# A change to a kernel

A Trainium2 kernel in Tile. Each change is traced through the code before it is run; then its result is given, and at the end why.

## The inputs

From the reference program:

~~~python
D_MODEL = 1024
BATCH = 1
SEQ = 256
DEPTH = 2
CTX_LEN = 256
GRID_W = 64
HEAD_DIM = 64
ATTN_WIDTH = D_MODEL // 2
N_HEADS = ATTN_WIDTH // HEAD_DIM
N_KV_HEADS = N_HEADS // 4
WINDOW = 128
ATTN_BLOCK = 128
ROPE_BASE = 10000.0
POOL_WINDOWS = (2, 4, 8, 16)
POOL_WIDTH = D_MODEL // 4
POOL_GROUP = POOL_WIDTH // 4
RET_HEADS = 4
RET_WIDTH = D_MODEL // 4
RET_DV = RET_WIDTH // RET_HEADS
RET_DK = RET_DV // 2
RET_CHUNK = 128
MIX_WIDTH = ATTN_WIDTH + POOL_WIDTH + RET_WIDTH
IN_SPLITS = (ATTN_WIDTH, N_KV_HEADS * HEAD_DIM, N_KV_HEADS * HEAD_DIM, POOL_WIDTH,
             RET_HEADS * RET_DK, RET_HEADS * RET_DK, RET_WIDTH, RET_WIDTH)
IN_WIDTH = ATTN_WIDTH + 2 * N_KV_HEADS * HEAD_DIM + POOL_WIDTH + 2 * RET_HEADS * RET_DK + 2 * RET_WIDTH
FFN_DIM = ((8 * D_MODEL // 3 + 127) // 128) * 128
N_EXPERTS = 8
TOP_K = 2
LN_EPS = 1e-5
NEG_INF = -1e30
kernel_name = "hybrid_flow_block"
_drawn_inputs = setup_inputs
def setup_inputs(seed: int = 0) -> dict:
    key = jax.random.key(seed)
    ks = jax.random.split(key, 32)
    f32 = jnp.float32
    def nrm(k, shape, s):
        return jax.random.normal(k, shape, f32) * s
    beta = (8.0 * DEPTH) ** -0.25
    nd, nm = (DEPTH + 1) // 2, DEPTH // 2
    base_decay = jnp.log(1.0 - 2.0 ** (-5.0 - jnp.arange(RET_HEADS, dtype=f32)))
    D = D_MODEL
    return {
        "x": nrm(ks[0], (BATCH, SEQ, D), 1.0),
        "c": nrm(ks[1], (BATCH, D), 1.0),
        "ctx": nrm(ks[2], (BATCH, CTX_LEN, D), 1.0),
        "c_ctx": nrm(ks[3], (D,), 1.0),
        "w_mod": nrm(ks[4], (DEPTH, D, 6 * D), D ** -0.5),
        "b_mod": nrm(ks[5], (DEPTH, 6 * D), 0.02),
        "w_in": nrm(ks[6], (DEPTH, D, IN_WIDTH), D ** -0.5),
        "attn_sink": nrm(ks[7], (DEPTH, N_HEADS), 0.5),
        "pool_w": nrm(ks[8], (DEPTH, len(POOL_WINDOWS), POOL_GROUP, POOL_GROUP), POOL_GROUP ** -0.5),
        "pool_scale": 1.0 + nrm(ks[9], (DEPTH, POOL_WIDTH), 0.1),
        "ret_log_decay_fwd": base_decay[None, :] * jnp.exp(nrm(ks[10], (DEPTH, RET_HEADS), 0.1)),
        "ret_log_decay_bwd": base_decay[None, :] * jnp.exp(nrm(ks[11], (DEPTH, RET_HEADS), 0.1)),
        "w_out": nrm(ks[12], (DEPTH, MIX_WIDTH, D), beta * MIX_WIDTH ** -0.5),
        "ln1_g": 1.0 + nrm(ks[13], (DEPTH, D), 0.02),
        "ln1_b": nrm(ks[14], (DEPTH, D), 0.02),
        "ln2_g": 1.0 + nrm(ks[15], (DEPTH, D), 0.02),
        "ln2_b": nrm(ks[16], (DEPTH, D), 0.02),
        "ffn_w_gate": nrm(ks[17], (nd, D, FFN_DIM), D ** -0.5),
        "ffn_w_up": nrm(ks[18], (nd, D, FFN_DIM), D ** -0.5),
        "ffn_w_down": nrm(ks[19], (nd, FFN_DIM, D), beta * FFN_DIM ** -0.5),
        "moe_router": nrm(ks[20], (nm, D, N_EXPERTS), D ** -0.5),
        "moe_w_gate": nrm(ks[21], (nm, N_EXPERTS, D, FFN_DIM), D ** -0.5),
        "moe_w_up": nrm(ks[22], (nm, N_EXPERTS, D, FFN_DIM), D ** -0.5),
        "moe_w_down": nrm(ks[23], (nm, N_EXPERTS, FFN_DIM, D), beta * FFN_DIM ** -0.5),
    }
def setup_inputs(seed=0):
    import zlib
    import numpy as np
    out = dict(_drawn_inputs(seed))
    spreads = {}
    factors = {'attn_sink': 64.0, 'pool_scale': 3.067, 'ret_log_decay_bwd': 2.844}
    for name, (base, spread) in spreads.items():
        noise = np.random.default_rng([zlib.crc32(name.encode()), seed]).standard_normal(out[name].shape)
        drawn = base * np.exp(spread * noise) if base else spread * noise
        out[name] = __import__('jax').numpy.asarray(drawn.astype(out[name].dtype))
    for name, factor in factors.items():
        out[name] = (out[name] * factor).astype(out[name].dtype)
    return out
~~~

## The kernel

This version passes the check below. Parts that the changes do not touch are left out, as marked.

~~~python
import math
from contextlib import ExitStack
from itertools import chain
import numpy as np
import concourse.bass as bass
import concourse.tile as tile
from concourse import mybir
from concourse.bass import ds
import concourse._compat as _compat
def _warn_once_fixed(msg, *args, **kwargs):
    pass
_compat.warn_once_per_call_stack = _warn_once_fixed
# ... lines 13 to 17 left out
OP = mybir.AluOpType
AX = mybir.AxisListType
ET = mybir.EngineType
PSUM = bass.MemoryType.PSUM
D = 1024
T = 256
NT = 512
L = 2
KT = 8
FT = 22
E = 8
HD = 64
# ... lines 30 to 43 left out
def _constants():
# ... lines 45 to 65 left out
    for m in range(128):
        d = m % HD
        pos = (t // 64 if d < HD // 2 else t % 64).astype(np.float32)
# ... lines 69 to 78 left out
    put("before", np.where(p[:, None] < p[None, :], 1.0, 0.0))
    put("ones", 1.0)
    put("slots", np.arange(128)[None, :])
# ... lines 82 to 88 stand in the diff
def _band():
    a = np.zeros((T, 4, T), np.float32)
    for g, w in enumerate(WINDOWS):
# ... lines 92 to 99 left out
def prep(x, c, ctx, c_ctx, w_mod, b_mod, w_in, attn_sink, pool_w, pool_scale, ret_log_decay_fwd,
# ... lines 101 to 122 left out
    rows = np.concatenate([np.concatenate(q), a(512, 1024)])
# ... lines 124 to 127 left out
    vec = []
# ... lines 129 to 160 left out
        self.on = True
# ... lines 162 to 167 left out
    def after(self, ap, write, eng=None):
        lo, hi, p = self.span(ap)
        t = 0.0
        for l, h, q, w, e, end in self.seen.get(ap.name, ()):
# ... lines 172 to 227 left out
        self.eng, self.name, self.pace = eng, name, pace
# ... lines 229 to 237 left out
    live = [[g, ()] for g in streams]
# ... lines 239 to 273 left out
def run(gen):
    for _ in gen:
        pass
def build(tc, a, dbg=None):
    nc = tc.nc
    pace = Pace()
    V, S, G, P, Y = (Engine(e, n, pace) for e, n in
                     ((nc.vector, "V"), (nc.scalar, "S"), (nc.gpsimd, "G"), (nc.tensor, "P"), (nc.sync, "D")))
    es = ExitStack()
    con = es.enter_context(tc.tile_pool(name="con", bufs=1))
    banks = ExitStack()
    scope = {"ps": banks.enter_context(tc.tile_pool(name="ps", bufs=8, space=PSUM))}
    es.enter_context(tc.manual_schedule())
    def bank(name="b"):
# ... lines 288 to 296 left out
    XT = con.tile([128, KT, NT], F32, name="XT")
# ... lines 298 to 304 left out
    MOD = [con.tile([128, 48, 2], F32, name=f"MOD{l}") for l in range(L)]
    NSINK = con.tile([128, L, 8], F32, name="NSINK")
    CNTI = con.tile([128, 4, E], I32, name="CNTI")
    RAW = [con.tile([128, 2048], F32, name=f"raw{i}") for i in range(2)]
# ... lines 309 to 313 left out
    def vec(l, off, n):
        return VEC[:, l * _VL + off:l * _VL + off + n]
# ... lines 316 to 322 left out
        P.matmul(out, lhsT=sh, rhs=mh, start=start, stop=False)
        P.matmul(out, lhsT=sh, rhs=ml, start=False, stop=False)
        P.matmul(out, lhsT=sl, rhs=mh, start=False, stop=stop)
# ... lines 326 to 336 left out
    order = weave([a["wib"][0, i] for i in range(4)], mods(0, 1) + mods(0, 2), WEAVE0)
# ... lines 338 to 343 left out
    pos = {"load": 0, "split": 0, "use": 0, "w": 0, "piece": 0, "held": False}
    slots = {}
# ... lines 346 to 372 left out
    def pump(ahead=1):
# ... lines 374 to 391 left out
    def turn(kind):
        i = pos["use"]
        return i < len(order) and order[i][0] == kind
# ... lines 395 to 410 left out
    def gemv(l, p, late=None):
# ... lines 412 to 429 left out
        V.tensor_tensor(MOD[l][:, 16 * p:16 * p + 16].rearrange("p (j t) i -> p j t i", j=4),
                        tv[:, :, :, 0:2],
                        vec(l, 16 * p, 16).rearrange("p (j t) -> p j t", j=4)[:, :, :, None].to_broadcast([128, 4, 4, 2]),
                        OP.add)
        yield ()
# ... lines 435 to 442 stand in the diff
        sh, sc = (MOD[l][:, 8 * c:8 * c + 8] for c in ((0, 1) if which == 1 else (3, 4)))
        g2 = con.tile([128, KT, 2], F32, name=f"G{l}{which}")
        b2 = con.tile([128, KT, 2], F32, name=f"B{l}{which}")
        V.tensor_scalar(g2, sc, 1.0, None, op0=OP.add)
        V.tensor_tensor(b2, g2, b[:, :, None].to_broadcast([128, KT, 2]), OP.mult)
# ... lines 448 to 454 left out
        V.tensor_scalar(ag, vec(l, o, 8), ALPHA, None, op0=OP.mult)
        V.tensor_scalar(ab, vec(l, o + 8, 8), ALPHA, None, op0=OP.mult)
        return ag, ab
    def residual(l, chunk, f, b, h):
        s = tokens(h)
        V.scalar_tensor_tensor(XT[:, f, s], b, MOD[l][:, 8 * chunk + f, h:h + 1], XT[:, f, s], op0=OP.mult, op1=OP.add)
    def stats(k, h, st):
# ... lines 462 to 465 left out
        else:
            G.tensor_tensor(sq, XT[:, k, s], XT[:, k, s], OP.mult)
        yield (sq,)
        j = k % 2
        P.matmul(st[32 * j:32 * j + 32, :T], lhsT=ones32, rhs=XT[:, k, s], start=k < 2, stop=k >= KT - 2)
        P.matmul(st[64 + 32 * j:96 + 32 * j, :T], lhsT=ones32, rhs=sq, start=k < 2, stop=k >= KT - 2)
# ... lines 472 to 478 stand in the diff
        V.tensor_scalar(w[:, :, h:], w[:, :, h:], 0.0, None, op0=OP.max)
        S.activation(w[:, :, h:], w[:, :, h:], AF.Sqrt, bias=eps)
        V.reciprocal(w[:, :, h:], w[:, :, h:])
        V.tensor_tensor(w[:, :, :h], m_, w[:, :, h:], OP.mult)
# ... lines 483 to 498 left out
    def warm(func):
        S.activation(dummy, eps, func)
    def norm(st, out):
        s = half("ssb")
        S.activation(s, st[:, :T], AF.Copy)
        yield (s,)
# ... lines 505 to 511 stand in the diff
        out.append((rm[:, :T], rm[:, T:]))
        yield ()
    def apply_norm(k, h, nm):
        xk = XT[:, k:k + 2, tokens(h)]
        rs, mr = (x[:, None, :].to_broadcast([128, 2, T]) for x in nm)
        V.tensor_tensor(xk, xk, rs, OP.mult)
        V.tensor_tensor(xk, xk, mr, OP.subtract)
    def keep(k, h, ag, ab):
        xk = XT[:, k, tokens(h)]
        S.activation(xk, xk, AF.Identity, bias=ab[:, k:k + 1], scale=ag[:, k:k + 1])
    def modulate(k, h, gb, slot=None):
        pair = con.tile([128, 2, T], F32, name="pair", tag=f"pair{h if slot is None else slot}", bufs=1)
        for i in range(2):
            S.activation(pair[:, i], XT[:, k + i, tokens(h)], AF.Identity, scale=gb[0][:, k + i, h:h + 1],
                         bias=gb[1][:, k + i, h:h + 1])
# ... lines 527 to 541 left out
    def open_mixer(l):
        M = ExitStack()
        at = M.enter_context(tc.tile_pool(name=f"at{l}", bufs=1))
        scope["tmp"] = M.enter_context(tc.tile_pool(name=f"tm{l}", bufs=8 - l))
# ... lines 546 to 552 left out
        l, at = t["l"], t["at"]
# ... lines 554 to 594 left out
        return all(x in t["have"] for x in n)
# ... lines 596 to 638 left out
        l, at = t["l"], t["at"]
# ... lines 640 to 643 left out
        sb, pe_, nms = {}, {}, {}
# ... lines 645 to 753 left out
        l, at = t["l"], t["at"]
# ... lines 755 to 758 left out
        red = at.tile([128, 8 - 4 * l, 4], F32, name="hred")
# ... lines 760 to 805 left out
        sp = spread(red, 4, outs)
# ... lines 807 to 824 left out
        parts = [(n, st) for st in range(2 - t["l"]) for n in "pra"]
# ... lines 826 to 878 left out
    at = t0["at"]
# ... lines 880 to 930 left out
    accs = [bank() for _ in range(6)]
# ... lines 932 to 1025 left out
    sts, done = [None, None], [0, 0]
# ... lines 1027 to 1031 left out
    scope["tmp"] = Fs.enter_context(tc.tile_pool(name="tmf", bufs=4))
    def norm_and_feed(h, sts, gb):
        nms = []
# ... lines 1035 to 1046 left out
    def gate_up(w, bs, h, n):
        for i in range(2):
            for k in range(KT):
                c = slice(256 * k + 128 * i, 256 * k + 128 * i + 128)
                s = slice(T * h, T * h + n)
                if i == 0 and k % 2 == 0:
                    yield (HL[:, k:k + 2, s],)
                mm3(bs[i][:, s], w[0][:, c], w[1][:, c], HH[:, k, s], HL[:, k, s], k == 0, k == KT - 1)
            yield ()
    ws, bs = [], []
# ... lines 1057 to 1096 left out
    def down(out, m, f, w, s):
        c = slice(1024 * (f % 2) + 128 * m, 1024 * (f % 2) + 128 * m + 128)
        h1, h0 = hs[f]
        mm3(out, w[0][:, c], w[1][:, c], h1[:, s], h0[:, s], f in (0, FL), f in (FL - 1, FT - 1))
# ... lines 1101 to 1103 left out
        bs = [bank() for _ in range(KT)]
# ... lines 1105 to 1131 left out
    sts, done = [None, None], [0, 0]
    accs = []
# ... lines 1134 to 1144 left out
        accs.extend(bank() for _ in range(3))
# ... lines 1146 to 1160 left out
        nms = []
# ... lines 1162 to 1171 left out
    RGU = []
# ... lines 1173 to 1175 left out
        RGU.append(rg.enter_context(tc.tile_pool(name="rg", bufs=1)).tile([128, 4096], F32, name="rgu0"))
# ... lines 1177 to 1184 left out
    YT = XT[:, :, T:]
# ... lines 1186 to 1225 left out
    wr = Bx.enter_context(tc.tile_pool(name="wr", bufs=1))
    RGU.insert(0, wr.tile([128, 4096], F32, name="rgu1"))
    AHEAD = [[wr.tile([128, 2048], F32, name=f"p{u}{i}", tag=f"g{3 * u - 6 + i}") for i in range(3)] for u in (2, 3)]
    RD = RAW
    rt = Bx.enter_context(tc.tile_pool(name="rt", bufs=1))
    FC = FT // 2
    NU = E * FC
    eid = [None] * E
    stream = {}
# ... lines 1235 to 1243 left out
    def load_gu(u):
        if u < NU:
            for c in ((slice(0, 2048), slice(2048, 4096)) if u == NU - 1 else (slice(0, 4096),)):
                Y.dma_start(RGU[u % 2][:, c], src_of(u)[:, c])
    def load_d(u):
        if u < NU:
            Y.dma_start(RD[u % 2], src_of(u)[:, 4096:])
# ... lines 1251 to 1269 left out
    def split_g(u, i, parts=1):
        if u < NU:
            q = (2 * part.get(u, u) + i) % 3
            n = 2048 // parts
            for j in range(parts):
                c = slice(n * j, n * j + n)
                split(RGU[u % 2][:, 2048 * i:2048 * i + 2048][:, c], GHI[q][:, c], GLO[q][:, c])
                yield ("rest",)
            if i == 1 and not stream:
                load_gu(u + 2)
    def split_d(u, parts=1, eng=None):
        if u < NU:
            n = 2048 // parts
            for j in range(parts):
                c = slice(n * j, n * j + n)
                split(RD[u % 2][:, c], DHI[u % 2][:, c], DLO[u % 2][:, c], eng)
                yield ("rest",)
            load_d(u + 2)
    load_first(1, d=False)
    Dp.close()
    sp = Dp.enter_context(tc.tile_pool(name="sp", bufs=1, side="right"))
    SP = sp.tile([128, 3072], F32R, name="SP")
    BEFORE, ONES = SP[:, 0:128], SP[:, 128:256]
    V.tensor_copy(BEFORE, cst("before"))
# ... lines 1294 to 1297 left out
    sts, done = [None, None], [0, 0]
    nms = []
# ... lines 1300 to 1315 left out
    def normed():
        yield from sums(0, sts, done)
        yield from norm(sts[0], nms)
# ... lines 1319 to 1321 left out
    def by_token():
# ... lines 1323 to 1345 left out
        LG = rt.tile([128, 2, E], F32, name="LG")
# ... lines 1347 to 1350 left out
    def to_tokens():
        yield from normed()
        yield from by_token()
    merge(pace, pump, to_tokens(), last_out())
    AHEAD.append([con.tile([128, 2048], F32, name=f"p4{i}", tag=t) for i, t in enumerate(("wh0", "wl0", "wh1"))])
    load_first(4)
    LG = box["LG"]
    pace.on = False
# ... lines 1359 to 1361 left out
    def rank(dst, v, n, tmp):
        sh = [128, n, 8, 8]
        gt, eq = (x[:, :64 * n].rearrange("p (n e j) -> p n e j", e=8, j=8) for x in tmp)
        vj = v[:, :, None, :].to_broadcast(sh)
        ve = v[:, :, :, None].to_broadcast(sh)
        V.tensor_tensor(gt, vj, ve, OP.is_gt)
        V.tensor_tensor(eq, vj, ve, OP.is_equal)
# ... lines 1369 to 1379 stand in the diff
    b = bank()
    P.matmul(b[:, :E], lhsT=BEFORE, rhs=SELR[:, 0], start=True, stop=True)
    P.matmul(b[:, E:3 * E], lhsT=ONES, rhs=SELR[:, 0:1].to_broadcast([128, 2, E]), start=True, stop=False)
    P.matmul(b[:, E:2 * E], lhsT=BEFORE, rhs=SELR[:, 1], start=False, stop=False)
    P.matmul(b[:, 2 * E:3 * E], lhsT=ONES, rhs=SELR[:, 1], start=False, stop=True)
# ... lines 1385 to 1388 left out
    OS = [sp.tile([128, T], F32R, name=f"os{i}") for i in range(3)]
# ... lines 1390 to 1392 left out
    HT = [SP[:, 2048 + 512 * i:2560 + 512 * i].rearrange("p (v n) -> p v n", v=2) for i in range(2)]
    OGS = sp.tile([128, 2, 2, 128], F32R, name="og")
    OG = [OGS[:, :, n] for n in range(2)]
    XE = [XE2[:, 0], XE2[:, 1], XE3]
    YE = XE3.rearrange("p k v q -> p (k v q)").rearrange("p (j v n) -> p j v n", j=2, v=2)
    banks.close()
# ... lines 1399 to 1420 stand in the diff
                for v, src in ((0, TH), (1, TL)):
# ... lines 1422 to 1432 stand in the diff
            P.matmul(bb[0][:, 128 * i:128 * i + 128], lhsT=og[:, i], rhs=IDR, start=True, stop=True)
        V.tensor_copy(OS[x], bb[0])
        for i in range(2):
            P.matmul(bb[1][:, 0:2], lhsT=og[:, i], rhs=gates[:, i], start=i == 0, stop=i == 1)
        V.tensor_copy(GS[x][:, 0:2], bb[1][:, 0:2])
        V.tensor_tensor(GS[x][:, 2:3], GS[x][:, 0:1], GS[x][:, 1:2], OP.add)
        yield
    def halves(*bs):
        return lambda i: (bs[i % len(bs)][:, :T], bs[i % len(bs)][:, T:], bs[i % len(bs)])
    def gate_up(u, x, ks, b=None):
        if b is None:
            b = BK[4 + 2 * (u % 2)]
        for k in ks:
            q = (2 * part.get(u, u) + k // 4) % 3
            c = slice(512 * (k % 4), 512 * (k % 4) + 512)
            mm3(b, XE[x][:, k, 0], XE[x][:, k, 1], GHI[q][:, c], GLO[q][:, c], k == 0, k == KT - 1)
    def swi(u):
        b = BK[4 + 2 * (u % 2)]
        h = HX[2 * (u % 2)]
        S.activation(h, b[:, :256], AF.Silu)
        V.tensor_tensor(h, h, b[:, 256:], OP.mult)
    def flips(u):
        b = BK[4 + 2 * (u % 2)]
        h = HX[2 * (u % 2)]
        for i in range(2):
            P.transpose(b[:, 128 * i:128 * i + 128], h[:, 128 * i:128 * i + 128], IDENT)
        ht = HT[count["ht"] % 2]
        count["ht"] += 1
        split(b[:, :256], ht[:, 0], ht[:, 1])
        return ht
    def accs(s):
        return BK[2 * (s % 2):2 * (s % 2) + 2]
    def down_to(acc, w, ht, c):
        for kk in range(2):
            for hf in range(2):
                sl = slice(1024 * kk + 512 * hf, 1024 * kk + 512 * hf + 512)
                mm3(acc[hf], ht[:, 0, 128 * kk:128 * kk + 128], ht[:, 1, 128 * kk:128 * kk + 128],
                    DHI[w][:, sl], DLO[w][:, sl], c == 0 and kk == 0, c == FC - 1 and kk == 1)
    def down_e(u, ht):
        s, c = divmod(u, FC)
        down_to(accs(s), u % 2, ht, c)
    def weighted(acc, x, ye=None):
        if ye is None:
            ye = YE[:, count["ye"] % 2]
            count["ye"] += 1
# ... lines 1478 to 1483 stand in the diff
        for j, (b_, x, hf) in enumerate(todo):
            ye = yes[j]
            for k2 in range(2):
                b = bs[k2]
                for kk in range(2):
                    k = 2 * k2 + kk
# ... lines 1490 to 1571 stand in the diff
            self.parts = 128 // m
            self.nk = KT // self.parts
            self.h, self.ht = h[:, :T // self.parts], ht[:, :2 * m]
        def gate_up(self, gu, ks, b):
            m, n = self.m, self.parts
            b = b[:, :NT // n].rearrange("p (i n) -> p i n", i=2)
            for k in ks:
                w = gu[k // 4][:, 512 * (k % 4):512 * (k % 4) + 512].rearrange("p (i h n) -> p h i n", i=2, h=n)
                for j in range(n):
                    P.matmul(b[m * j:m * j + m], lhsT=self.xs(k)[:, :m], rhs=w[:, j], start=k == 0, stop=k == KT - 1)
        def swish(self, b):
            n = T // self.parts
            S.activation(self.h, b[:, :n], AF.Silu)
            V.tensor_tensor(self.h, self.h, b[:, n:2 * n], OP.mult)
        def turn(self, b):
# ... lines 1587 to 1597 left out
        def down(self, rows, c):
            m, n = self.m, self.parts
            w = min(D // n, 512)
            for kk in range(2):
                for o in range(0, D, w):
# ... lines 1603 to 1612 stand in the diff
        ye = XE2[:, 0].rearrange("p k v q -> p (k v q)")[:, 1024:].rearrange("p (v n) -> p v n", v=2)
        follow = REPEAT if again else FOLLOW
        def out(u):
            f.down(first_d(u), u)
# ... lines 1617 to 1655 left out
    def beside_first(m):
        area = halves(BK[0], BK[1])
# ... lines 1658 to 1660 left out
        og = SP[:, 2048:2688].rearrange("p (i q) -> p i q", i=2)
        for i in range(2):
            for j, (s, w) in enumerate(((1, 128), (1, 128), (2, 64))):
                V.tensor_scalar(og[:, i, 128 * j:128 * j + w], cst("slots")[:, :w], 128.0 * (j % 2) + 1.0, pos_of(s)[:, i],
                                op0=OP.add, op1=OP.is_equal)
        yield
        for k in range(KT):
            for v, src in ((0, TH), (1, TL)):
                for i in range(2):
                    P.matmul(BK[v][:, :320], lhsT=src[:, i, 128 * k:128 * k + 128], rhs=og[:, i], start=i == 0, stop=i == 1)
                for j, x in enumerate((XE[1][:, k, v], XE3[:, k, v], XS[:, k, v])):
# ... lines 1672 to 1674 left out
                    else:
                        S.activation(x, o, AF.Copy)
            yield
        for j in range(2):
            yield from gather_out(1 + j, og[:, :, 128 * j:128 * j + 128], gates_of(1), area(0))
# ... lines 1680 to 1689 stand in the diff
                            cst("slots")[:, None, :m].to_broadcast([128, 128 // m, m]), 1.0, pos[:, i], op0=OP.add,
                            op1=OP.is_equal)
    def gather_few(area, m):
        for k2 in range(KT // 2):
            b = area(k2)
            for kk in range(2):
                for v, src in ((0, TH), (1, TL)):
                    for i in range(2):
                        k = 2 * k2 + kk
                        P.matmul(b[:, 128 * kk + 64 * v:128 * kk + 64 * v + m], lhsT=src[:, i, 128 * k:128 * k + 128],
# ... lines 1700 to 1706 stand in the diff
        n = 1 + len(few)
        units = []
        for c in range(FC):
            units.append((0, c))
            units += [(1 + i // FC, i % FC) for i in range(len(few) * c, len(few) * c + len(few))]
        stream.update({u0 + i: (([s] + few)[j], c) for i, (j, c) in enumerate(units)})
        end = u0 + len(units)
        part.update({u0 + n * c: u0 + c for c in range(FC)})
        nxt = s + 1 + len(few)
        x = nxt % 2
        side = []
        def swish(b, h):
            w = h.shape[1]
            S.activation(h, b[:, :w], AF.Silu)
            V.tensor_tensor(h, h, b[:, w:2 * w], OP.mult)
# ... lines 1722 to 1731 left out
        def few_in(u, ks):
            f.gate_up((RGU[u % 2][:, :2048], RGU[u % 2][:, 2048:]), ks, BK[4])
            if ks[-1] == KT - 1:
                load_gu(u + 2)
                f.swish(BK[4])
# ... lines 1737 to 1743 stand in the diff
                yield
                for j in range(0, parts, 2):
# ... lines 1746 to 1769 stand in the diff
                    for i in range(2):
                        P.matmul(b[:, v], lhsT=src[:, i, 128 * k:128 * k + 128], rhs=OGS[:, i], start=i == 0, stop=i == 1)
                S.activation(XE3[:, k], b[:, :, 1], AF.Copy)
                xk = XL[k // 4][:, k % 4, :m]
                V.tensor_copy(xk, b[:, 0, 0, :m])
                V.tensor_tensor(xk, xk, b[:, 1, 0, :m], OP.add)
# ... lines 1776 to 1782 stand in the diff
            if side:
                try:
# ... lines 1785 to 1793 stand in the diff
            for xe, b, _ in here:
                gate_up(u, xe, range(0, 4), b)
            few_in(u + 1, range(0, KT))
            if len(few) == 2 and c == FC // 2:
                from_stash(m)
            for xe, b, _ in here:
                if xe == 2:
                    f.turn(BK[4][:, T:])
                gate_up(u, xe, range(4, 8), b)
                swish(b, HX[1 + xe])
# ... lines 1804 to 1818 stand in the diff
            down_to(HEAVY[0][2], u % 2, hts[0], c)
# ... lines 1820 to 1826 stand in the diff
                side.append(gather_few(lambda i: BK[6 + i % 2][:, :T], m))
            if c < FC - 1:
                run(split_g(u + n, 1, 2))
# ... lines 1830 to 1871 stand in the diff
    IDR = sp.tile([128, 128], F32R, name="IDR")
    def pos_of(s):
        return (POSN if s == 0 else POSM)[:, :, s:s + 1]
    def gates_of(s):
        return GH[:, :, s]
# ... lines 1877 to 1882 left out
    turn = rt.tile([128, E], F32, name="turn")
    BP = rt.tile([128, 6, E], F32, name="BP")
    many = rt.tile([128, E], F32, name="many")
    few = rt.tile([128, 1], F32, name="few")
# ... lines 1887 to 1892 left out
        V.tensor_tensor(CNT[:, 0], NAT[:, 4], cst("first"), OP.add)
# ... lines 1894 to 1937 left out
    def tokens_of(s):
        return nc.values_load(C0[0:1, 0:1] if s == 0 else CNTI[0:1, 0, s:s + 1], engines=mybir.ALL_ENGINES,
                              min_val=0, max_val=T)
    number = {0: tokens_of(0)}
# ... lines 1942 to 1956 left out
    for s in range(1, E):
        eid[s] = nc.values_load(CNTI[0:1, 1, s:s + 1], engines=[ET.SP], min_val=0, max_val=E - 1)
    for s in (1, 3, 5):
        for i in range(2):
            lookup[FC * s + 1 + i] = nc.values_load(CNTI[0:1, 2 + i, s:s + 1], engines=[ET.SP], min_val=0, max_val=NU - 1)
# ... lines 1962 to 2008 stand in the diff
def kernel(**inputs):
    import concourse.bacc as _bacc
    from concourse.bass_utils import run_bass_kernel_spmd as _run
# ... lines 2012 to 2023 left out
~~~

## The check

Each version is built for the chip and then run in the instruction-level simulator with its race detector on. The run must end, and the outputs must be finite and agree with the reference within bounds. A version can fail by a data race, a semaphore race, a deadlock, NaN or inf, wrong values, a read of memory that it has not written, or a refusal by the build. The simulator fills memory that was never written with NaN and refuses most reads of bytes that still belong to an earlier tile. Tile gives a tile its slot at its first write; tiles of one tag take their slots in the order in which the code first writes them, while other ready work may be reordered; a deadlock over slots is found when the kernel is built. The race detector takes semaphore waits and drains, with what follows from them, as order. Queue order serves between TensorE's matmuls and transposes, except in the row-tile case below; on another engine it does not order a compute instruction's write after an earlier compute instruction's read, whatever the distance. It also counts as data races, when nothing orders them, two engines on one PSUM bank and 32-partition quadrant, reads included; two matmuls from different row tiles of one tiling mode into one bank and quadrant; and two Pool instructions in which different Q7 cores both read or both write the same 16 partitions, the cores being counted from each operand's start partition. A wait on an engine's compute instruction covers its earlier compute instructions. Most reads of SBUF or PSUM bytes last written under another tensor's name are refused, padding included.

## Change 1, to the kernel above

~~~diff
--- before.py
+++ after.py
@@ -82,7 +82,7 @@
     e = np.arange(8)
     put("eless", (e[None, :] < e[:, None]).astype(np.float32).reshape(1, 64))
     put("eidx", e[None, :])
-    order = np.array([[0, 1, 2, 3, 4, 5, 6, 7], [0, 1, 7, 6, 2, 3, 4, 5], [0, 1, 7, 2, 6, 3, 4, 5], [0, 1, 7, 2, 6, 3, 5, 4]])
+    order = np.array([[0, 1, 2, 3, 4, 5, 6, 7], [0, 1, 7, 6, 4, 2, 3, 5], [0, 1, 7, 2, 6, 3, 4, 5], [0, 1, 7, 2, 6, 3, 5, 4]])
     put("order", np.diff(order, axis=0, prepend=0).reshape(1, 32))
     put("first", np.where(e == 0, 1024.0, 0.0)[None, :])
     return ca, cb, cc
@@ -435,8 +435,14 @@
     def gemvs(l, *ps_, late=None):
         for p in ps_:
             yield from gemv(l, p, late if p == ps_[-1] else None)
+    fixed = {}
+    def scratch(shape, name, tag):
+        if tag in fixed:
+            fixed[tag].reverse()
+            return fixed[tag][0]
+        return con.tile(shape, F32, name=name, tag=tag, bufs=2)
     def half(name):
-        return con.tile([128, T], F32, name=name, tag="half", bufs=2)
+        return scratch([128, T], name, "half")
     def tmp(name):
         return scope["tmp"].tile([128, NT], F32, name=name, tag="w")
     def scales(l, which, g=None, b=None):
@@ -472,7 +478,7 @@
     def spread(red, n, outs):
         h = n // 2
         nt = red.shape[1]
-        w = con.tile([128, nt, n], F32, name="w", tag=f"sp{n}", bufs=2)
+        w = scratch([128, nt, n], "w", f"sp{n}")
         m_, q_ = red[:, :, :h], red[:, :, h:]
         V.tensor_tensor(w[:, :, :h], m_, m_, OP.mult)
         V.tensor_tensor(w[:, :, h:], q_, w[:, :, :h], OP.subtract)
@@ -505,7 +511,7 @@
         b = bank()
         for j in range(2):
             P.transpose(b[:, 128 * j:128 * j + 128], s[:, 128 * j:128 * j + 128], IDENT)
-        red = con.tile([128, 2, 2], F32, name="red", tag="red", bufs=2)
+        red = scratch([128, 2, 2], "red", "red")
         V.reduce_sum(red, b[:, :T].rearrange("p (j v h r) -> p j v h r", v=2, h=2, r=32)[:, :, :, :, 0], axis=AX.X)
         rm = bank()
         yield from spread(red, 2, [(rm[:, :T], rm[:, T:])])
@@ -1369,11 +1375,15 @@
         V.tensor_tensor(eq, eq, ex("eless")[:, None].to_broadcast(sh), OP.mult)
         V.tensor_tensor(gt, gt, eq, OP.add)
         V.reduce_sum(dst, gt, axis=AX.X)
+    KEPT = [half("kept") for _ in range(2)]
+    fixed.update(half=KEPT[:], **{t: [scratch([128, 2, 2], "s", t) for _ in range(2)] for t in ("red", "sp2")})
+    for t in fixed["red"] + fixed["sp2"]:
+        G.memset(t, 0.0)
     SEL = rt.tile([128, 2, E], F32, name="SEL")
     SELR = rt.tile([128, 2, E], F32R, name="SELR")
     NAT = rt.tile([128, 6, E], F32, name="NAT")
     C0 = con.tile([128, 1], I32, name="C0")
-    rank(SEL, LG, 2, (half("gt"), half("eq")))
+    rank(SEL, LG, 2, KEPT)
     V.tensor_scalar(SELR, SEL, 2.0, None, op0=OP.is_lt)
     SEL = SELR.bitcast(F32)
     box["lo"]()
@@ -1399,22 +1409,25 @@
     ps8 = Bx.enter_context(tc.tile_pool(name="ps8", bufs=1, space=PSUM))
     BK = [ps8.tile([128, 512], F32, name=f"bk{i}") for i in range(8)]
     count = {"ye": 0, "ht": 0}
-    KEPT = [half("kept") for _ in range(2)]
     HX = [t[:, i] for t in (con.tile([128, 2, T], F32, name="hx", tag=f"pair{j}", bufs=1) for j in range(2)) for i in range(2)]
     def one_hot(n, pos, og=None):
         og = OG[n] if og is None else og
         for i in range(2):
             V.tensor_scalar(og[:, i], cst("slots"), 128.0 * n + 1.0, pos[:, i], op0=OP.add, op1=OP.is_equal)
         return og
-    def gather(n, pos, gates, x, area):
-        if n == 0:
-            one_hot(n, pos)
-            yield
-        yield from gather_in(n, x, area)
-        yield from gather_out(x, OG[n], gates, area(KT // 2))
-    def gather_in(n, x, area, ks=range(KT // 2)):
-        og = OG[n]
-        for k2 in ks:
+    def gather(s, few, area):
+        one_hot_of(s, few)
+        yield
+        yield from gather_in(s % 2, area)
+        yield from gather_out(s % 2, OG[0], gates_of(s), area(KT // 2))
+    def one_hot_of(s, few):
+        if few:
+            one_hot_few(pos_of(s), 64)
+        else:
+            one_hot(0, pos_of(s))
+    def gather_in(x, area):
+        og = OG[0]
+        for k2 in range(KT // 2):
             bb = area(k2)
             for kk in range(2):
                 k = 2 * k2 + kk
@@ -1422,11 +1435,7 @@
                     for i in range(2):
                         P.matmul(bb[kk][:, 128 * v:128 * v + 128], lhsT=src[:, i, 128 * k:128 * k + 128],
                                  rhs=og[:, i], start=i == 0, stop=i == 1)
-            if len(bb) == 3:
-                S.activation(XE[x][:, 2 * k2:2 * k2 + 2], bb[2].rearrange("p (k v q) -> p k v q", k=2, v=2), AF.Copy)
-            else:
-                for kk in range(2):
-                    S.activation(XE[x][:, 2 * k2 + kk], bb[kk].rearrange("p (v q) -> p v q", v=2), AF.Copy)
+            S.activation(XE[x][:, 2 * k2:2 * k2 + 2], bb[2].rearrange("p (k v q) -> p k v q", k=2, v=2), AF.Copy)
             yield
     def gather_out(x, og, gates, bb):
         for i in range(2):
@@ -1478,6 +1487,13 @@
         S.activation(ye[:, 0], acc, AF.Copy, scale=GS[x][:, 2:3])
         V.scalar_tensor_tensor(ye[:, 1], acc, GS[x][:, 2:3], ye[:, 0].bitcast(F32), op0=OP.mult, op1=OP.subtract)
         return ye
+    def add_rows(k, b, last):
+        if last:
+            for kk in range(2):
+                residual(1, 5, k + kk, b[:, T * kk:T * kk + T], 0)
+            done[0] += 2
+        else:
+            V.tensor_tensor(YT[:, k:k + 2], YT[:, k:k + 2], b.rearrange("p (k t) -> p k t", k=2), OP.add)
     def scatter_of(todo, bs, last=False):
         yes = [weighted(b, x) for b, x, hf in todo[:2]]
         yield
@@ -1490,82 +1506,32 @@
                     for v in range(2):
                         P.matmul(b[:, T * kk:T * kk + T], lhsT=ye[:, v, 128 * k:128 * k + 128], rhs=OS[x],
                                  start=v == 0, stop=v == 1)
-                if last:
-                    for kk in range(2):
-                        residual(1, 5, 4 * hf + 2 * k2 + kk, b[:, T * kk:T * kk + T], 0)
-                    done[0] += 2
-                else:
-                    yv = YT[:, 4 * hf + 2 * k2:4 * hf + 2 * k2 + 2]
-                    V.tensor_tensor(yv, yv, b.rearrange("p (k t) -> p k t", k=2), OP.add)
+                add_rows(4 * hf + 2 * k2, b, last)
                 if k2 == 1 and j + 2 < len(todo):
                     yes.append(weighted(*todo[j + 2][:2]))
                 yield
-    def scatter(s):
-        return scatter_of([(b, s % 2, hf) for hf, b in enumerate(accs(s))], (BK[5], BK[7]), s + 1 == E)
-    def drain(s):
-        u = FC * s + FC - 1
-        x = (s + 1) % 2
-        run(split_g(u + 1, 0, 2))
-        swi(u)
-        gate_up(u + 1, x, range(0, 4))
-        run(split_g(u + 1, 1, 2))
-        ht = flips(u)
-        gate_up(u + 1, x, range(4, 6))
-        down_e(u, ht)
-        sc = scatter(s)
-        next(sc)
-        gate_up(u + 1, x, range(6, 8))
-        run(sc)
-        swi(u + 1)
-        run(split_g(u + 2, 0, 2))
-        run(split_d(u + 1))
-    def segment(places):
-        side = []
-        first, last = places[0], places[-1]
-        def aside(c):
-            if side:
-                try:
-                    next(side[0])
-                    if c >= 9:
-                        run(side[0])
-                except StopIteration:
-                    side.pop(0)
-        for s in places:
-            x = s % 2
-            for c in range(FC):
-                u = FC * s + c
-                if s == first and c == 0:
-                    if s == 1:
-                        run(split_g(u, 0, 2))
-                        gate_up(u, x, range(0, 4))
-                        run(split_g(u, 1, 2))
-                        gate_up(u, x, range(4, 8))
-                        run(split_d(u, 2))
-                    continue
-                if s > first or c > 1 or s == 1:
-                    run(split_g(u, 0, 2))
-                    swi(u - 1)
-                gate_up(u, x, range(0, 4))
-                run(split_g(u, 1, 2))
-                rows = split_d(u, 2)
-                next(rows)
-                ht = flips(u - 1)
-                aside(c)
-                gate_up(u, x, range(4, 8))
-                run(rows)
-                down_e(u - 1, ht)
-                if c == 0:
-                    side.append(scatter(s - 1))
-                if c == 2 and s + 1 < E:
-                    side.append(gather(0, pos_of(s + 1), gates_of(s + 1), (s + 1) % 2, halves(BK[5], BK[7])))
-                if c == 7 and s + 1 == E:
-                    for f in range(KT):
-                        G.tensor_scalar(YT[:, f], YT[:, f], MOD[1][:, 40 + f, 0:1], None, op0=OP.mult)
-                        G.tensor_tensor(XT[:, f, :T], XT[:, f, :T], YT[:, f], OP.add)
-        for g in side:
-            run(g)
-        if last + 1 < E:
-            drain(last)
+    def finish(act, turn, outer, scatter):
+        nms.clear()
+        sts[:], done[:] = [None, None], [0, 0]
+        spare = [BK[4], BK[6]]
+        scope["bank"] = lambda: spare[0] if spare.reverse() is None else None
+        def last_rows_out():
+            act()
+            turn()
+            warm(AF.Sqrt)
+            outer()
+            for _ in scatter():
+                yield ()
+        pace.on = True
+        merge(pace, pump, normed(), last_rows_out())
+        pace.on = False
+        del scope["bank"]
+        OUT = RGU[NU % 2][:, :KT * T].rearrange("p (k t) -> p k t", k=KT)
+        for k in range(0, KT, 2):
+            apply_norm(k, 0, nms[0])
+            for i in (k, k + 1):
+                S.activation(OUT[:, i], XT[:, i, :T], AF.Identity, bias=vec(1, 72 + i, 1), scale=vec(1, 64 + i, 1))
+            nc.sync.dma_start(a["out"][:, k:k + 2], OUT[:, k:k + 2])
     class Few:
         def __init__(self, m, xs, h, ht, outs):
             self.m, self.xs, self.outs = m, xs, outs
@@ -1603,10 +1569,20 @@
                     j = o * n // D
                     P.matmul(self.outs[o // w if n == 1 else 0][m * j:m * j + m, :w], lhsT=self.ht[:, m * kk:m * kk + m],
                              rhs=rows[:, D * kk + o:D * kk + o + w], start=c == 0 and kk == 0, stop=c == FC - 1 and kk == 1)
-        def to_tokens(self, ye, j, c, b):
+        def to_tokens(self, ye, j, c, b, x=0):
             p = slice(self.m * j, self.m * j + self.m)
             for v in range(2):
-                P.matmul(b, lhsT=ye[p, v, 128 * c:128 * c + 128], rhs=OS[0][p], start=v == 0, stop=v == 1)
+                P.matmul(b, lhsT=ye[p, v, 128 * c:128 * c + 128], rhs=OS[x][p], start=v == 0, stop=v == 1)
+        def scatter(self, acc, x, bs, last):
+            ye = weighted(acc[:, :D // self.parts], x)
+            yield
+            for k2 in range(KT // 2):
+                b = bs[k2 % 2]
+                for kk in range(2):
+                    j, c = divmod(2 * k2 + kk, self.nk)
+                    self.to_tokens(ye, j, c, b[:, T * kk:T * kk + T], x)
+                add_rows(2 * k2, b, last)
+                yield
     def first_place(m, again, side):
         f = Few(m, lambda k: HX[k // 2][:, 128 * (k % 2):128 * (k % 2) + 128], sil.rearrange("p k n -> p (k n)"), KEPT[0],
                 BK[2:4])
@@ -1680,10 +1656,83 @@
     XS = XE2[:, 0].rearrange("p k v q -> p (k v q)")[:, :1024].rearrange("p (k v q) -> p k v q", k=KT, v=2)
     XL = [HX[1].rearrange("p (k q) -> p k q", q=64), sil.rearrange("p k n -> p (k n)").rearrange("p (k q) -> p k q", q=64)]
     HEAVY = ((1, BK[6], BK[0:2]), (2, BK[7], BK[2:4]))
-    def from_stash(m):
+    def from_stash(m, xs=XS):
         for i in range(2):
             k4 = slice(4 * i, 4 * i + 4)
-            V.tensor_tensor(XL[i][..., :m], XS[:, k4, 0, :m].bitcast(F32), XS[:, k4, 1, :m].bitcast(F32), OP.add)
+            V.tensor_tensor(XL[i][..., :m], xs[:, k4, 0, :m].bitcast(F32), xs[:, k4, 1, :m].bitcast(F32), OP.add)
+    def places(todo, side):
+        kinds = dict(todo)
+        before = []
+        def few_of(u):
+            return Few(64, lambda k: XL[k // 4][:, k % 4], HX[2 * (u % 2)], HX[2 * (u % 2)][:, 128:], accs(u // FC)[:1])
+        def bank_of(u):
+            return BK[4 + 2 * (u % 2)]
+        def inner(u, ks):
+            if kinds[u // FC]:
+                few_of(u).gate_up((RGU[u % 2][:, :2048], RGU[u % 2][:, 2048:]), ks, bank_of(u))
+            else:
+                gate_up(u, (u // FC) % 2, ks)
+        def act(u):
+            if kinds[u // FC]:
+                few_of(u).swish(bank_of(u))
+            else:
+                swi(u)
+        def turn(u):
+            if kinds[u // FC]:
+                few_of(u).turn(bank_of(u)[:, T:])
+            else:
+                before.append(flips(u))
+        def outer(u):
+            s, c = divmod(u, FC)
+            if kinds[s]:
+                few_of(u).down(RD[u % 2], c)
+                load_d(u + 2)
+            else:
+                down_to(accs(s), u % 2, before.pop(), c)
+        def scatter(s):
+            last = s + 1 == E
+            if kinds[s]:
+                return few_of(FC * s).scatter(accs(s)[0], s % 2, (BK[5], BK[7]), last)
+            return scatter_of([(b, s % 2, hf) for hf, b in enumerate(accs(s))], (BK[5], BK[7]), last)
+        def aside(n):
+            for _ in range(n):
+                while side and next(side[0], side) is side:
+                    side.pop(0)
+        u0 = FC * todo[0][0]
+        for s, few in todo:
+            for c in range(FC):
+                u = FC * s + c
+                if few and c == 0:
+                    from_stash(64, XE[s % 2])
+                if not few:
+                    run(split_g(u, 0, 2))
+                if u > u0:
+                    act(u - 1)
+                inner(u, range(0, 4))
+                if not few:
+                    run(split_g(u, 1, 2))
+                    rows = split_d(u, 2)
+                    next(rows)
+                if u > u0:
+                    turn(u - 1)
+                aside(2 if c < 9 else 8)
+                inner(u, range(4, 8))
+                if not few:
+                    run(rows)
+                if u > u0:
+                    outer(u - 1)
+                if few:
+                    load_gu(u + 2)
+                if u > u0 and c == 0:
+                    side.append(scatter(s - 1))
+                if c == 1 and s + 1 < E:
+                    side.append(gather(s + 1, kinds[s + 1], halves(BK[5], BK[7])))
+                if c == 7 and s + 1 == E:
+                    for f in range(KT):
+                        G.tensor_scalar(YT[:, f], YT[:, f], MOD[1][:, 40 + f, 0:1], None, op0=OP.mult)
+                        G.tensor_tensor(XT[:, f, :T], XT[:, f, :T], YT[:, f], OP.add)
+        aside(100)
+        finish(lambda: act(NU - 1), lambda: turn(NU - 1), lambda: outer(NU - 1), lambda: scatter(E - 1))
     def one_hot_few(pos, m):
         for i in range(2):
             V.tensor_scalar(OG[0][:, i].rearrange("p (j q) -> p j q", q=m),
@@ -1700,7 +1749,7 @@
                                  rhs=OG[0][:, i, :m], start=i == 0, stop=i == 1)
             S.activation(XS[:, 2 * k2:2 * k2 + 2, :, :m], b.rearrange("p (k v q) -> p k v q", k=2, v=2)[..., :m], AF.Copy)
             yield
-    def group(s, few, m):
+    def group(s, few, m, then):
         u0 = FC * s
         f = Few(m, lambda k: XL[k // 4][:, k % 4], HX[0], HX[0][:, 128:], (BK[5],))
         parts, nk = f.parts, f.nk
@@ -1737,7 +1786,10 @@
         def few_out(u):
             f.down(RD[u % 2], units[u - u0][1])
             load_d(u + 2)
-        def first_few():
+        def keep_few():
+            for i in range(4 // parts):
+                S.activation(KEPT[i], BK[5][:, T * i:T * i + T], AF.Copy)
+        def kept_few(bs):
             ye = OG[1]
             for c in range(nk):
                 weighted(KEPT[c // 2][:, 128 * (c % 2):128 * (c % 2) + 128], 0, ye)
@@ -1746,24 +1798,26 @@
                     if j:
                         yield
                     for i in range(2):
-                        f.to_tokens(ye, j + i, 0, BK[6 + i][:, :T])
+                        f.to_tokens(ye, j + i, 0, bs[i][:, :T])
                     for i in range(2):
                         y = YT[:, nk * (j + i) + c]
-                        V.tensor_tensor(y, y, BK[6 + i][:, :T], OP.add)
+                        V.tensor_tensor(y, y, bs[i][:, :T], OP.add)
             yield
+        def hand_over():
+            yield from kept_few((BK[6], BK[7]))
             yield from gather_out(0, OG[0], gates_of(few[1]), (BK[6][:, :T], BK[7][:, :T]))
-            one_hot(0, pos_of(nxt))
+            one_hot_of(nxt, then)
+        run(split_g(u0, 0, 2))
         if s == 1:
-            run(split_g(u0, 0, 2))
             one_hot_few(pos_of(few[0]), m)
             from_stash(m)
-            gate_up(u0, 1, range(0, 4), BK[6])
-            run(split_g(u0, 1, 2))
-            load_gu(u0 + 2)
-            gate_up(u0, 1, range(4, 8), BK[6])
-            swish(BK[6], HX[2])
-            run(split_d(u0))
-        else:
+        gate_up(u0, 1, range(0, 4), BK[6])
+        run(split_g(u0, 1, 2))
+        load_gu(u0 + 2)
+        gate_up(u0, 1, range(4, 8), BK[6])
+        swish(BK[6], HX[2])
+        run(split_d(u0))
+        if s > 1:
             for k in range(KT):
                 b = BK[k % 6].rearrange("p (v n q) -> p v n q", v=2, n=2)
                 for v, src in ((0, TH), (1, TL)):
@@ -1776,7 +1830,7 @@
             run(gather_out(2, OG[1], gates_of(s), (BK[0][:, :T], BK[1][:, T:])))
         run(gather_out(0, OG[0], gates_of(few[0]), (BK[4][:, T:], BK[5][:, T:])))
         if len(few) == 1:
-            one_hot(0, pos_of(nxt))
+            one_hot_of(nxt, then)
         else:
             one_hot_few(pos_of(few[1]), m)
         def aside():
@@ -1785,9 +1839,6 @@
                     next(side[0])
                 except StopIteration:
                     side.pop(0)
-        sc = scatter_of([(b, xe, hf) for xe, _, bs in HEAVY for hf, b in enumerate(bs)],
-                        (BK[6], BK[7]) if len(few) == 2 else (BK[4], BK[7]))
-        gn = gather_in(0, x, halves(BK[0], BK[1]), range(2 * len(few) - 2, 4))
         for c in range(FC):
             u = u0 + c * n
             here = HEAVY if c else HEAVY[1:]
@@ -1804,15 +1855,14 @@
             few_out(u + 1)
             if len(few) == 2:
                 if c == FC // 2:
-                    for i in range(4 // parts):
-                        S.activation(KEPT[i], BK[5][:, T * i:T * i + T], AF.Copy)
+                    keep_few()
                 few_in(u + 2, range(0, 4))
                 hts = turned()
                 few_in(u + 2, range(4, 8))
                 if c == FC - 3:
-                    side.append(gather_in(0, x, halves(BK[6], BK[7]), range(0, 2)))
+                    side.append(gather_in(x, halves(BK[6], BK[7])))
                 if c == FC // 2:
-                    side.append(first_few())
+                    side.append(hand_over())
                 aside()
             else:
                 hts = turned()
@@ -1820,7 +1870,8 @@
             if len(few) == 2:
                 f.turn(BK[4][:, T:])
             aside()
-            run(split_g(u + n, 0, 2))
+            if c < FC - 1:
+                run(split_g(u + n, 0, 2))
             down_to(HEAVY[1][2], u % 2, hts[1], c)
             aside()
             if c == 2 and len(few) == 2:
@@ -1830,42 +1881,24 @@
             else:
                 for g in side:
                     run(g)
-                next(sc)
             if len(few) == 2:
                 few_out(u + 2)
             if c < FC - 1:
                 load_gu(u + n + 2)
                 run(split_d(u + n))
-        pieces = chain(split_g(end, 1, 4), split_d(end, 4), split_g(end + 1, 0, 4))
-        for g in (gn, sc, gn, sc):
-            next(g, None)
-            next(pieces)
-        load_gu(end + 2)
-        run(gn)
-        ks = 0
-        for _ in sc:
-            next(pieces, None)
-            if ks < KT:
-                gate_up(end, x, range(ks, ks + 2))
-                ks += 2
-        ye = weighted(BK[5][:, :D // parts], 0, YE[:, 0, :, :D // parts])
-        if ks < KT:
-            gate_up(end, x, range(ks, KT))
-        for k2 in range(4):
-            b = BK[6 + k2 % 2] if len(few) == 2 else BK[4 + 3 * (k2 % 2)]
-            for kk in range(2):
-                f.to_tokens(ye, (2 * k2 + kk) // nk, (2 * k2 + kk) % nk, b[:, T * kk:T * kk + T])
-            yv = YT[:, 2 * k2:2 * k2 + 2]
-            V.tensor_tensor(yv, yv, b.rearrange("p (k t) -> p k t", k=2), OP.add)
-        run(pieces)
-        run(gather_out(x, OG[0], gates_of(nxt), (BK[5][:, :T], BK[5][:, T:])))
-        if nxt in (3, 5):
-            one_hot(1, pos_of(nxt))
-            one_hot_few(pos_of(nxt + 1), m)
-        swi(end)
-        for v in range(u0, end):
-            del stream[v]
+        stream.clear()
         part.clear()
+        if len(few) == 1:
+            run(gather_in(x, halves(BK[6], BK[7])))
+        sc = scatter_of([(b, xe, hf) for xe, _, bs in HEAVY[::-1 if x else 1] for hf, b in enumerate(bs)], (BK[5], BK[7]))
+        keep_few()
+        next(sc)
+        rest = chain(sc, kept_few((BK[5], BK[7])), gather_out(x, OG[0], gates_of(nxt), (BK[5][:, :T], BK[5][:, T:])))
+        if then is not None:
+            return [rest]
+        run(rest)
+        one_hot(1, pos_of(nxt))
+        one_hot_few(pos_of(nxt + 1), m)
     POSN = NAT[:, 0:2]
     POSM = rt.tile([128, 2, E], F32, name="POSM")
     GH = rt.tile([128, 2, E, 2], F32R, name="GH")
@@ -1962,47 +1995,28 @@
     for u in (FC, FC + 1):
         load_gu(u)
         load_d(u)
-    number.update({s: tokens_of(s) for s in (1, 3, 5)})
+    number.update({s: tokens_of(s) for s in (1, 3, 4, 5)})
     with tc.If(number[1] > 128) as c1:
         with tc.If(number[3] > 64) as c2:
-            group(1, [2], 64)
             with tc.If(number[3] > 128) as c3:
-                group(3, [4], 64)
+                group(1, [2], 64, None)
                 with tc.If(number[5] > 128) as c5:
-                    group(5, [6], 64)
+                    group(3, [4], 64, None)
+                    places([(7, False)], group(5, [6], 64, False))
                 with c5.Else():
-                    segment([5, 6])
+                    places([(s, False) for s in (5, 6, 7)], group(3, [4], 64, False))
             with c3.Else():
-                segment([3, 4, 5, 6])
+                places([(s, False) for s in (3, 4, 5, 6, 7)], group(1, [2], 64, False))
         with c2.Else():
-            with tc.If(number[3] > 32) as c4:
-                group(1, [2, 3], 64)
-            with c4.Else():
-                group(1, [2, 3], 32)
-            segment([4, 5, 6])
+            with tc.If(number[4] > 64) as c8:
+                places([(s, False) for s in (4, 5, 6, 7)], group(1, [2, 3], 64, False))
+            with c8.Else():
+                with tc.If(number[3] > 32) as c4:
+                    places([(s, s in (4, 7)) for s in (4, 5, 6, 7)], group(1, [2, 3], 64, True))
+                with c4.Else():
+                    places([(s, s in (4, 7)) for s in (4, 5, 6, 7)], group(1, [2, 3], 32, True))
     with c1.Else():
-        segment([1, 2, 3, 4, 5, 6])
-    segment([7])
-    sts, done = [None, None], [0, 0]
-    nms = []
-    spare = [BK[4], BK[6]]
-    scope["bank"] = lambda: spare[0] if spare.reverse() is None else None
-    def last_rows_out():
-        u = NU - 1
-        swi(u)
-        ht = flips(u)
-        warm(AF.Sqrt)
-        down_e(u, ht)
-        for _ in scatter(E - 1):
-            yield ()
-    pace.on = True
-    merge(pace, pump, normed(), last_rows_out())
-    OUT = RGU[NU % 2][:, :KT * T].rearrange("p (k t) -> p k t", k=KT)
-    for k in range(0, KT, 2):
-        apply_norm(k, 0, nms[0])
-        for i in (k, k + 1):
-            S.activation(OUT[:, i], XT[:, i, :T], AF.Identity, bias=vec(1, 72 + i, 1), scale=vec(1, 64 + i, 1))
-        nc.sync.dma_start(a["out"][:, k:k + 2], OUT[:, k:k + 2])
+        places([(s, False) for s in range(1, E)], [])
     Bx.close()
     Dp.close()
     es.close()
~~~

### Trace

1. The hunks, in order.
- `order` row 1 becomes `[0,1,7,6,4,2,3,5]`; `put("order", ...)` still holds 32 values.
- `scratch`/`fixed`: once `fixed` holds a tag, `half`, `spread`'s `w` and `norm`'s `red` reuse two standing tiles (tags `half`, `sp2`, `red`, `bufs=2`).
- `KEPT` moves before `rank` and serves as `gt`/`eq`; four `[128,2,2]` tiles are zeroed by `G.memset`.
- `gather` takes `(s, few, area)`; `gather_in` always runs four trips on `OG[0]`.
- `add_rows` is factored out; `drain`/`segment` go; `finish` holds the tail (BK4/BK6, `OUT` in `RGU[0]`).
- `Few.to_tokens` gains `x`; `Few.scatter` is new.
- `from_stash` gains `xs`; `places` is new (BK4/6, `accs`, BK5/7, `XL`, `HX`, `XE`).
- `group` gains `then`, `keep_few`, `kept_few`, `hand_over`, a new prologue and tail.
- The `If` tree gains `c8` on `number[4]`; every leaf ends in `places` and `finish`.

2. Slots. `half`, `red` and `sp2` each take two standing tiles with `bufs=2`. `KEPT[0]` is first written by `V.tensor_tensor(gt, vj, ve, OP.is_gt)`, `KEPT[1]` by the `is_equal`, both in columns 0..127. The earlier `norm` tiles are released before that. Later `half()` calls return `KEPT` tiles, so no third tile waits for a slot. `fixed.update(half=KEPT[:]` reverses a copy, which leaves `KEPT`'s order alone. In `finish`, `S.activation(s, st[:, :T], AF.Copy)` writes all 256 columns before the transposes read them.

3. The memsets. GpSimd writes SBUF, which is legal. The four targets are distinct tiles starting at partition 0, so each core keeps its own 16 partitions. `w` is written by `V.tensor_tensor(w[:, :, :h], m_, m_` before any read.

4. Which branch runs? Each expert gets about 64 of 512 assignments on average, and a random router on modulated inputs skews this. The counts cannot be formed here, so each leaf is traced. The code that applies `order` is left out. Under `c8.Else`, row 1 puts rank 4 at place 4 and rank 5 at place 7. With `number[4]` at most 64 both fit 64 slots, provided ranks descend. Row 1 and `s in (4, 7)` agree.

5. `places`, all heavy, `u0 = 11`. At c=0: `split_g(11,0)`, `inner` into `bank_of(11)` = BK6, no `act`. At u=12: `act(11)` fills `HX[2]`, `turn(11)` pushes `ht`, `outer(11)` pops it into `accs(1)` = BK2,3. `scatter(s-1)` is appended at c=0 after `outer(u-1)`. It has 5 yields and `gather` has 1+4+at least 1. Two steps per trip from c=1 to 8 give 16, and c=9 adds 8. So `XE[(s+1)%2]` is complete before its c=0. `scatter(6)` is first in the list and ends by c=3, ahead of the c==7 fold of `YT`.

6. Could `gather(s+1)` overwrite `OS[x]`, `GS[x]` while `scatter(s-1)`, with the same x, needs them? The list is first-in first-out: `side.pop(0)` follows only exhaustion, so the scatter is traced completely first and Tile orders the overwrite after its reads.

7. The group tail. The old code split unit `end` and ran `load_gu(end + 2)`. Now `places` starts with `u == u0` and does that itself. `stream.clear()` re-enables `if i == 1 and not stream: load_gu(u + 2)`. For `group(1,[2,3])`: n=3, `end = 11+33 = 44 = FC*4`. The few units load `u+2`: `few_in(43)` loads 45, `few_in(42)` loads 44. Heavy unit 41 is loaded by `few_in(39)`, and `load_gu(u + n + 2)` at u=38 loads 43. Down rows: `few_out(42)` and `few_out(43)` load 44 and 45. No load is dropped or doubled. For n=2, `end = 33`: `few_in(32)` loads 34. Heavy unit 31's `load_gu` at u=29 loads 33, so 33 and 34 are both present.

8. Is `YE` clobbered? `YE` aliases `XE3`, and heavy xe=2 reads `XE3` through its last `gate_up`, before `next(sc)`. With `then is None`, `run(rest)` finishes before the next group's `S.activation(XE3[:, k], ...)`. `kept_few` uses `OG[1]` as `ye`, and `one_hot(1, pos_of(nxt))` rewrites it afterwards.

9. Bank overlap of `rest` with the next place. For nxt=4, x=0, `accs(4)` = BK0,1. `HEAVY[::1]` lists BK0,1 first, so `next(sc)` does `weighted` on both before `outer(44)` writes BK0. For nxt=3, 5 or 7, x=1, `accs` = BK2,3, and the reversed order weights those first. Within `places`, the other pair is first written at place nxt+1, if there is one, after `rest` has run. BK5 is copied by `keep_few()` before the scatter overwrites it.

10. Does `gather_out(x, OG[0])` come late enough? With x=0 it overwrites `GS[0]`, `OS[0]`, which `kept_few` reads; the `chain` puts it last. With x=1 it overwrites `OS[1]` after `sc`. `gather(s+1)` rewrites `OG[0]` only after `rest` is exhausted. `XE[x]` for x=1 is overwritten by `gather_in` after the loop, past the heavy reads.

11. `XS` aliases `XE2[:, 0]`. `gather_in(0)` starts at c=8 and `from_stash` reads `XS` at c=5. `hand_over` is appended at c=5 and calls `one_hot_of(nxt, then)` before `gather_in` starts, again by list order. Any remainder runs in `for g in side: run(g)`, ahead of `from_stash(64, XE[0])`.

12. The few path in `places`. `one_hot_few(pos, 64)` fills all 128 columns, so `gather_in` writes whole `XE` rows, and `xs[:, k4, 0, :64]` is a `[128,4,64]` view matching `XL[i]`. `XL[0]` is `HX[1]`; the few tiles use `HX[0]`/`HX[2]`. `self.h` is columns 0..127 and `ht` 128..255. `gate_up` uses columns 0..255 of the bank and `turn` is given 256..511. `down` writes `[64j:64j+64, :512]` of `accs(s)[0]`, in disjoint quadrants. `few_of` builds a new object per call; `turn`'s body is left out.

13. Row tiles in `Few.scatter`. With parts=2, nk=4, `divmod(2*k2+kk, 4)` gives j=0,0 | 0,0 | 1,1 | 1,1 on BK5, BK7, BK5, BK7. Within one bank trip j is constant. BK5 passes from row tile 0 to row tile 1 between k2=0 and k2=2. `add_rows(0, b, last)` reads the bank on VectorE in between; it waits on the j=0 matmuls, and the k2=2 matmul waits on it. In `kept_few`, rows j and j+1 go to separate banks `bs[i]`, each followed by its VectorE add. For m=32, `keep_few` fills `KEPT[0]` only, and c in 0..1 reads only that tile.

14. `weighted(acc[:, :512], x)` matches the whole-bank shape of the heavy calls. Mixed transitions: from few 4 to heavy 5, `load_gu(u+2)` and `load_d(u+2)` follow their readers. `before` holds at most one entry. From heavy 6 to few 7, `from_stash` precedes `inner`.

15. `finish` in each branch. `nms.clear()` and `sts[:], done[:] = ...` mutate the lists that `normed` closes over. `OUT` in `RGU[0]` is written after unit 86's reads. BK4/BK6 are the spares, as unit 87 uses BK6 before the norm. The bodies of `bank`, `sums` and `merge` are left out. No tile is allocated in the printed parts of `finish`.

16. Weighing. No certain fault appears in the printed lines. The riskiest new access is BK5 changing row tile in `Few.scatter`, closed by `add_rows(2 * k2, b, last)`. Next is `accs(nxt)` against pending `rest`, closed by `HEAVY[::-1 if x else 1]` with `next(sc)`. The doubt left lies in unseen routing and `Few.turn` lines. The forecast is a pass.

Verdict before the run: it passes the check (chance of passing: 66 in 100).

### Result

The version passed the check.

## Why change 1 passed

A near version deadlocked:

~~~text
DeadlockException: Deadlock detected!
Tile sq_14202 (needed by I-14203, InstActivation from kernel.py::232) is waiting for a slot of tag 'half' of pool 'con' (bufs=2); all of that tag's slots are held by kept_6530, kept_6531.
If the tiles on a line above must be live at the same time, raise bufs= for their tag or give some of them another tag.
  line 2024, in kernel: with tile.TileContext(nc) as tc:
~~~

From that version to this one:

~~~diff
--- before.py
+++ after.py
@@ -436,6 +436,12 @@
         for p in ps_:
             yield from gemv(l, p, late if p == ps_[-1] else None)
+    fixed = {}
+    def scratch(shape, name, tag):
+        if tag in fixed:
+            fixed[tag].reverse()
+            return fixed[tag][0]
+        return con.tile(shape, F32, name=name, tag=tag, bufs=2)
     def half(name):
-        return con.tile([128, T], F32, name=name, tag="half", bufs=2)
+        return scratch([128, T], name, "half")
     def tmp(name):
         return scope["tmp"].tile([128, NT], F32, name=name, tag="w")
@@ -473,5 +479,5 @@
         h = n // 2
         nt = red.shape[1]
-        w = con.tile([128, nt, n], F32, name="w", tag=f"sp{n}", bufs=2)
+        w = scratch([128, nt, n], "w", f"sp{n}")
         m_, q_ = red[:, :, :h], red[:, :, h:]
         V.tensor_tensor(w[:, :, :h], m_, m_, OP.mult)
@@ -506,5 +512,5 @@
         for j in range(2):
             P.transpose(b[:, 128 * j:128 * j + 128], s[:, 128 * j:128 * j + 128], IDENT)
-        red = con.tile([128, 2, 2], F32, name="red", tag="red", bufs=2)
+        red = scratch([128, 2, 2], "red", "red")
         V.reduce_sum(red, b[:, :T].rearrange("p (j v h r) -> p j v h r", v=2, h=2, r=32)[:, :, :, :, 0], axis=AX.X)
         rm = bank()
@@ -1370,9 +1376,13 @@
         V.tensor_tensor(gt, gt, eq, OP.add)
         V.reduce_sum(dst, gt, axis=AX.X)
+    KEPT = [half("kept") for _ in range(2)]
+    fixed.update(half=KEPT[:], **{t: [scratch([128, 2, 2], "s", t) for _ in range(2)] for t in ("red", "sp2")})
+    for t in fixed["red"] + fixed["sp2"]:
+        G.memset(t, 0.0)
     SEL = rt.tile([128, 2, E], F32, name="SEL")
     SELR = rt.tile([128, 2, E], F32R, name="SELR")
     NAT = rt.tile([128, 6, E], F32, name="NAT")
     C0 = con.tile([128, 1], I32, name="C0")
-    rank(SEL, LG, 2, (half("gt"), half("eq")))
+    rank(SEL, LG, 2, KEPT)
     V.tensor_scalar(SELR, SEL, 2.0, None, op0=OP.is_lt)
     SEL = SELR.bitcast(F32)
@@ -1400,5 +1410,4 @@
     BK = [ps8.tile([128, 512], F32, name=f"bk{i}") for i in range(8)]
     count = {"ye": 0, "ht": 0}
-    KEPT = [half("kept") for _ in range(2)]
     HX = [t[:, i] for t in (con.tile([128, 2, T], F32, name="hx", tag=f"pair{j}", bufs=1) for j in range(2)) for i in range(2)]
     def one_hot(n, pos, og=None):
~~~

The weakest place was the slot count of tag `half` in pool `con` (`bufs=2`). The deciding rule comes from the message: a new tile of a tag cannot get a slot while live tiles hold all of them.

In the near version `half` still called `con.tile(..., tag="half", bufs=2)`, and `KEPT = [half("kept") for _ in range(2)]` took both slots. `finish` now runs `normed()` inside every leaf of the `If` tree, and it asks for `sq`. The message names that state: `sq_14202` waits while `kept_6530, kept_6531` hold both slots. The `KEPT` tiles are made outside the tree and used in several leaves, so likely neither is released before the tree ends.

The starting kernel had the same `KEPT` line. It was protected because `normed()` ran after the tree and after `segment([7])`, past the last use of `KEPT`.

This version closes it with `if tag in fixed:` in `scratch` and `fixed.update(half=KEPT[:], ...)`. After that line `half()` returns a `KEPT` tile and allocates nothing. `rank(SEL, LG, 2, KEPT)` names the two tiles outright, though `half("gt")` and `half("eq")` would by then return the same two; its `is_gt` and `is_equal` give both tiles their first write before the tree. The standing `red` and `sp2` tiles get theirs from `G.memset(t, 0.0)`; whether those two tags would fail without it is not run.

On a chip. No chip run of this version is shown, and a pass in the simulator leaves that open.

The trace in hindsight. Step 2 decided it: later `half()` calls return `KEPT` tiles, so no third tile waits.

Steps recounted: step 7, "`load_gu` at u=29 loads 33". For n=2 heavy units sit at 11+2c and `load_gu(u + n + 2)` at u=29 gives 33, so that number holds; no correction there. Step 13, "c in 0..1 reads only that tile", holds: m=32 gives parts 4, nk 2.

Step 4 rested on left-out routing lines, step 12 on `Few.turn`, step 15 on `bank`, `sums` and `merge`; the `sq` allocation stands in the left-out lines of `stats`, which step 15 does not list. The pass settles slot deadlock for all leaves at build, and values and races only for the leaf that ran.

To carry over. When a tail of code moves inside `If` branches, list each tag it allocates and count the tiles of that tag made outside the tree and used in several branches against `bufs`.
